# A change to a kernel

A Trainium2 kernel in raw Bass. Each change is traced through the code before it is run; then its result is given, and at the end why.

## The inputs

From the reference program:

~~~python
D_MODEL = 1024
BATCH = 1
SEQ = 512
DEPTH = 1
SB_HEADS = 8
SB_HEAD_DIM = 64
SB_WIDTH = SB_HEADS * SB_HEAD_DIM
SB_BLOCK = 128
GLA_HEADS = 4
GLA_DK = 64
GLA_DV = 128
GLA_KW = GLA_HEADS * GLA_DK
GLA_VW = GLA_HEADS * GLA_DV
GLA_RANK = 16
GLA_TAU = 16.0
GLA_CHUNK = 64
D_FF = 2816
CONV_WIDTH = 3
EPS = 1e-6
IN_SIZES = (SB_WIDTH, SB_WIDTH, SB_WIDTH,
            GLA_KW, GLA_KW, GLA_VW, GLA_VW,
            GLA_RANK,
            D_MODEL, D_MODEL)
IN_TOTAL = sum(IN_SIZES)
DEPTH_2 = 2
N_MIXERS = 2
N_A_LAYERS = (DEPTH_2 + 1) // 2
N_B_LAYERS = DEPTH_2 // 2
CHUNK = 128
GATE_WIDTH = D_MODEL
GATE_GROUPS = 8
GATE_GROUP_DIM = GATE_WIDTH // GATE_GROUPS
WINDOW_DILATIONS = ((128, 1), (512, 4), (2048, 16))
N_DIL_GROUPS = len(WINDOW_DILATIONS)
ATT_HEADS = 8
HEAD_DIM = 64
ATT_WIDTH = ATT_HEADS * HEAD_DIM
N_BUCKETS = 32
MAX_EXACT = N_BUCKETS // 2
REL_MAX_DISTANCE = max(w for w, _ in WINDOW_DILATIONS)
D_FF_2 = 4 * D_MODEL
NEG_INF = -1e30
def setup_inputs(seed=0):
    out = dict(first_inputs(seed))
    for name, value in second_inputs(seed + 1).items():
        if name != "x":
            out[name + "_2"] = value
    return out
def setup_inputs(seed=0):
    import zlib
    import numpy as np
    out = dict(_drawn_inputs(seed))
    spreads = {}
    factors = {'b_gate': 8.0,
     'b_alpha': 2.968,
     'gla_norm_g': 6.777,
     'norm_ffn_g': 3.176,
     'conv_b': 8.0,
     'a_ln_g_2': 2.889,
     'a_ln_b_2': 7.053}
    for name, (base, spread) in spreads.items():
        noise = np.random.default_rng([zlib.crc32(name.encode()), seed]).standard_normal(out[name].shape)
        drawn = base * np.exp(spread * noise) if base else spread * noise
        out[name] = __import__('jax').numpy.asarray(drawn.astype(out[name].dtype))
    for name, factor in factors.items():
        out[name] = (out[name] * factor).astype(out[name].dtype)
    return out
~~~

## The kernel

This version passes the check below. Parts that the changes do not touch are left out, as marked.

~~~python
import math
from contextlib import ExitStack
import numpy as np
import concourse.bass as bass
from concourse import mybir
F32 = mybir.dt.float32
F32R = mybir.dt.float32r
ALU = mybir.AluOpType
ACT = mybir.ActivationFunctionType
AX = mybir.AxisListType.X
P = 128
T = 512
# ... lines 13 to 37 left out
GLA_UNITS = [e for e in GLA_PLAN if e[0] in ("q", "k", "va", "vb", "gate")]
N_GLA, N_SB = len(GLA_UNITS), 24
SB_R, SB_G, SB_Q, SB_V, SB_PAIR = 3, 4, 6, 8, 6
STREAM = [("ga", 1), ("gla", N_GLA), ("sb", N_SB), ("branch", 8), ("wout", 8), ("ffin", 2 * KF), ("ffout", 3 * KD),
          ("cgv", 8), ("cgu", 8), ("cgout", 8),
          ("up00", 16), ("down00", 16), ("up01", 16), ("down01", 16),
          ("dil", 36), ("dilout", 4),
          ("up10", 16), ("down10", 16), ("up11", 16), ("down11", 16)]
U0 = {}
NU = 0
for _name, _n in STREAM:
    U0[_name] = NU
    NU += _n
A0 = {}
NA = 0
for _name, _n in [("ga", 1), ("gla", N_GLA), ("sb", N_SB), ("branch", 16), ("wout", 8), ("ffin", 2 * KF), ("ffout", 8),
                  ("cgu", 8), ("cgout", 8), ("up00", 16), ("down00", 8), ("up01", 16), ("down01", 8),
                  ("dil", 36), ("dilout", 12), ("up10", 16), ("down10", 8), ("up11", 16), ("down11", 8)]:
    A0[_name] = NA
    NA += _n
X_SPLITS = ["wout", "ffout", "cgout", "down01", "dilout"]
SQUARES = ["start", "wout", "ffout", "cgout", "down01", "dilout", "down11"]
NORMS = [n for n in SQUARES if n != "ffout"]
X0 = {n: KD * (i + 1) for i, n in enumerate(X_SPLITS)}
S0 = {n: KD * (i + (i > SQUARES.index("ffout"))) for i, n in enumerate(SQUARES)}
N0 = {n: i for i, n in enumerate(NORMS)}
R0 = {}
_n = 0
for _name, _c in [("ogla", 4), ("osb", 4), ("y", 8), ("ffin", KF), ("v", 4), ("ug", 8), ("up00", 16), ("up01", 16),
                  ("dilo", 4), ("up10", 16), ("up11", 16)]:
    R0[_name] = _n
    _n += _c
G_MIX, G_FFN, G_FIN, G_MIX2, G_MLP2, G_FIN2, G_BG = 0, 1, 2, 3, 5, 7, 8
C_CONV = 80
C_BA = C_CONV + 4 * KF
C_GG = C_BA + 2
C_LNG = C_GG + 4
C_LNB = C_LNG + KD
NP = C_LNB + KD
G_X1 = -(-NP // KD)
G_C1 = G_X1 + 1
START_BANKS = {1: 2, 2: 3}
WARM = 3
START_WEIGHTS = {0: 0, 1: 1}
BRANCH_BANKS = (0, 5, 6, 1)
CG_BANKS = (2, 3, 4, 5), (0, 1, 2, 3)
CGU_BANKS = (6, 7)
SPATIAL_BEHIND = {3: (0,), 4: (1, 2), 5: (3, 4), 6: (5, 6), 7: (7,)}
CO = {0: 0, 1: 512, 3: 896, 2: 1024}
ZO = {3: 0, 2: 512, 0: 896, 1: 1024}
CW = 1280
LOGIT = 512
DEN, NMAX, ROW = 2 * DH, 2 * DH + 2, 2 * DH + 4
TICKS = 4
STEPS = 32
DIL_UNITS = 36
LOGITS_AT, TURN_AT, SUMS_AT = {}, {}, {}
V_TURN_AT, V_SPLIT_AT = {}, {}
RESCALE_AT, WEIGHTS_AT = {}, {}
for _p in range(4):
    _d, _l = TICKS * (9 * _p + 6) - 1, TICKS * (9 * _p + 9)
    for _s in range(4):
        _n = 8 * _p + _s
        LOGITS_AT[_d + 3 * _s], TURN_AT[_d + 3 * _s + 2], SUMS_AT[_d + 3 * _s + 5] = _n, _n, _n
        _n += 4
        if _p < 3:
            LOGITS_AT[_l + 5 * _s + 1], TURN_AT[_l + 5 * _s + 3], SUMS_AT[_l + 5 * _s + 5] = _n, _n, _n
        else:
            LOGITS_AT[_l + (-2, -1, 1, 2)[_s]], TURN_AT[_l + (0, 1, 3, 4)[_s]], SUMS_AT[_l + 2 + _s] = _n, _n, _n
    for _o in range(3):
        _k = TICKS * (9 * _p + 3 * (_o + 1))
        V_TURN_AT[_k + (1 if _k < TICKS * DIL_UNITS else 0)] = 3 * _p + _o
# ... lines 110 to 115 stand in the diff
OUT_HI_AT = {148: 0, 150: 1, 151: 2}
OUT_LO_AT = {149: 0, 150: 1}
PART_BANKS = {4: 7, 5: 3, 6: 4, 7: 5}
LAST_PARTS = (0, 1, 4, 5, 2, 6, 3, 7)
UP_BANKS = {0: 2, 1: 6, 4: 3, 5: 4}
UP_FIRST, UP_PAIR = 8, 3
THIRD_BANK = 3
DIL_BANK = 4
OUT_BANKS = (2, 3)
LAST_TICK = TICKS * DIL_UNITS + KD + 1
HEAD_ROWS = slice(0, 64), slice(64, 128)
def step_of(n):
    return n // 8, n // 4 % 2, n % 4
def at(base, i=None, step=0):
    return base if i is None else i * step + base
class Chain:
    def __init__(self, eng, sem):
        self.eng, self.sem, self.n, self.i, self.step = eng, sem, 0, None, 0
    def __call__(self, ins):
        self.n += 1
        ins.then_inc(self.sem, 1)
        self.eng.wait_ge(self.sem, at(self.n, self.i, self.step))
    def loop(self, i, step, start=0):
        self.n -= start * step
        self.i, self.step, self.first = i, step, self.n
    def end(self, turns):
        assert self.n == self.first + self.step, (self.n - self.first, self.step)
        self.n = self.first + self.step * turns
        self.i = None
def build(nc, wst, xT, prm, cst, wup, wsT, bs, rb, onehot, fdram, out):
    es = ExitStack()
    with es:
        def sb(name, shape, dt=F32, st=es):
            return st.enter_context(nc.sbuf_tensor(name, shape, dt))
        def sem(name):
            return es.enter_context(nc.semaphore(name))
        raw = sb("raw", [P, 2, UT * P])
        whi = sb("whi", [P, SLOTS, UT * P], F32R)
        wlo = sb("wlo", [P, SLOTS, UT * P], F32R)
        h = sb("h", [P, KD, T])
        xhi = sb("xhi", [P, KD, T], F32R)
        xlo = sb("xlo", [P, KD, T], F32R)
        par = sb("par", [P, 224])
        con = sb("con", [P, 2, P])
        ident, ones = con[:, 0, :], con[:, 1, :]
        onesr = sb("onesr", [P, P], F32R)
        rbc = sb("rbc", [P, T])
        with ExitStack() as m1:
            osr = sb("osr", [P, 4, T], F32R, m1)
        with ExitStack() as m1:
            ssr = sb("ssr", [P, 2, T], F32R, m1)
        sq = sb("sq", [P, 2, T])
        rtmp = sb("rtmp", [P, T])
        ssum = sb("ssum", [P, T])
        few = sb("few", [P, 32])
        eps, eps2, rtok, rtk = few[:, 0:1], few[:, 1:2], few[:, 4:8], few[:, 8:16]
        PS = es.enter_context(nc.psum_tensor("ps", [P, 8 * T], F32))
        def bank(b, n=1):
            return PS[:, b * T:(b + n) * T]
        with ExitStack() as m1:
            o_gla = sb("o_gla", [P, 4, T], F32, m1)
            with ExitStack() as m:
                sq8 = sb("sq8", [P, KD, T], F32, m)
            gate_a = sb("gate_a", [P, KD, T], F32, m1)
            with ExitStack() as m:
                ga = sb("ga", [16, T], F32, m)
                wu = sb("wu", [16, 2 * P], F32, m)
                smask = sb("smask", [P, T], F32, m)
                gf = sb("gf", [P, 4, T], F32, m)
                gst = sb("gst", [P, 8, P], F32, m)
                gatt = sb("gatt", [P, 2, T], F32, m)
                gt = sb("gt", [P, 8, T], F32, m)
# ... lines 188 to 211 left out
            gs = sb("gs", [P, T], F32, m)
            ssum2 = sb("ssum2", [P, T], F32, m)
        with ExitStack() as m:
            wsr = sb("wsr", [P, 2, KD, P], F32R, m)
            wsf = sb("wsf", [P, KD, P], F32, m)
            bsb = sb("bsb", [P, KD, P], F32, m)
            rtm = sb("rtm", [P, 2, T], F32, m)
            vt = sb("vt", [P, NT, D], F32, m)
            vr = sb("vr", [P, 2, NT, D], F32R, m)
            ugh = sb("ugh", [P, KD, T], F32R, m)
            with ExitStack() as m2:
                uf = sb("uf", [P, KD, T], F32, m2)
            ugl = sb("ugl", [P, KD, T], F32R, m)
            st6 = sb("st6", [P, NT, 2, 6], F32, m)
            mv = sb("mv", [P, NT, 4], F32, m)
        with ExitStack() as m:
            mh = sb("mh", [P, 2, 16, T], F32R, m)
            mr = sb("mr", [P, 2, T], F32, m)
            ms = sb("ms", [P, 2, T], F32, m)
        with ExitStack() as m:
            oA = sb("oA", [P, NT, 4, ROW], F32, m)
            oB = sb("oB", [P, NT, 4, ROW], F32, m)
            oP = sb("oP", [P, NT, 4, ROW], F32, m)
            dqk = sb("dqk", [P, 3, 4, T], F32R, m)
            dvt = sb("dvt", [P, 3, 2, T], F32R, m)
            mtmp = sb("mtmp", [P, 2, T], F32, m)
            dvf = sb("dvf", [P, T], F32, m)
            dl = sb("dl", [P, 2, 2, 256], F32, m)
            cAB = sb("cAB", [P, 4, NT, 4, 2], F32, m)
            sb("behind_mlp", [P, 36 * T - 3 * NT * 4 * ROW - 23 * T - NT * 32], F32, m)
            with ExitStack() as m2:
                bias_a = sb("bias_a", [P, 4, LOGIT], F32, m2)
            orm = sb("orm", [P, 2, 2, T], F32R, m)
            bias_b = sb("bias_b", [P, 4, LOGIT], F32, m)
            dp = sb("dp", [P, 2, 2, 256], F32, m)
            dpt = sb("dpt", [P, 2, 2, 512], F32R, m)
            fsb = dp[0:8, :, :, :].rearrange("p a b c -> p (a b c)")
            with ExitStack() as m2:
                ohs = sb("ohs", [33, 24 + 4 * 256], F32, m2)
            oro = sb("oro", [P, 2, T], F32R, m)
            orr = [oro, orm[:, 0, :, :], orm[:, 1, :, :], dqk[:, 1, 0:2, :]]
        def gate(f):
            return gate_a[:, f, :] if f < KD else gate_b[:, f - KD, :]
        def ogla_pair(k):
            if k < 2:
                return sqk[:, 2 * k, :], sqk[:, 2 * k + 1, :]
            return osr[:, 2 * (k - 2), :], osr[:, 2 * (k - 2) + 1, :]
        def stick(x):
            return stk[:, x, :]
        def keep(x):
            return stk[:, 3 + x, :]
        def stick_and_keep(x, c):
            return stk[:, x:x + 4:3, c]
        def weights_pair(x):
            return (sw[:, 2, :], sw[:, 5, :]) if x == 0 else (sw[:, 3, :], sw[:, 4, :])
        def turned_bank(p, x):
            return bank(5, 3) if x and p < 3 else bank(2, 3)
        def products_bank(p):
            return bank(2 if p < 3 else 7)
        def bias_of(p):
            return (bias_a if p < 2 else bias_b)[:, 2 * (p % 2):2 * (p % 2) + 2, :]
        def part_bank(m):
            return bank(PART_BANKS.get(m, (A0["dilout"] + m) % 2))
        def up_bank(m):
            return bank(UP_BANKS.get(m, (A0["up10"] + m) % 2))
        def half_cols(half):
            return slice(half * T // 2, (half + 1) * T // 2)
        def half_bank(half):
            return bank((A0["down11"] + KD - 1 + half) % 2)[:, 0:T // 2]
        def half_tiles(half):
            return range(half * NT // 2, (half + 1) * NT // 2)
        def out_pair(j):
# ... lines 284 to 289 stand in the diff
        def step_out(n):
            p, part, t = step_of(n)
            o = oA[:, t, p, 0:DEN] if part else oB[:, 3 - t, p, 0:DEN]
            return o.rearrange("p (x d) -> p x d", x=2)
        def first_col(n):
            return P if step_of(n)[1:] == (1, 0) else 0
        def weigh(eng, p, parts):
            return [eng.tensor_tensor(o, o, cAB[:, k, :, p, :].unsqueeze(3).to_broadcast([P, NT, 2, DH]), ALU.mult)
                    for k, o in ((k, tile[:, :, p, 0:DEN].rearrange("p t (x d) -> p t x d", d=DH)) for k, tile in parts)]
        def hl(tile, k):
            return tile[:, 0, k, :], tile[:, 1, k, :]
        s_raw = [sem("raw0_loaded"), sem("raw1_loaded")]
        s_hi = sem("unit_hi_done")
        s_split = sem("unit_split_done")
        s_unit = sem("unit_multiplied")
        s_par = sem("params_loaded")
        s_h0 = [sem(f"h{m}_loaded") for m in range(KD)]
        s_pin = sem("decay_inputs_loaded")
        s_con = sem("constants_made")
        s_wz = sem("warm_up_zeroed")
        s_cst = sem("constants_loaded")
        s_free = sem("acc_bank_free")
        s_xhi = sem("x_hi_done")
        s_x = sem("x_split_done")
        s_sqd = sem("square_done")
        s_ss = sem("square_summed")
        s_ssp = sem("square_sums_split")
        s_nmm = sem("mean_square_multiplied")
        s_nsq = sem("rms_done")
        s_rb = sem("inverse_rms_done")
        s_rbb = sem("inverse_rms_spread")
        s_r = sem("operand_split_done")
        s_dch = sem("vector_chain")
        s_ach = sem("scalar_chain")
        s_pch = sem("pool_chain")
        s_gat = sem("gla_scores_copied")
        s_gdm = sem("decay_multiplied")
        s_gdc = sem("decay_vector_done")
        s_gad = sem("decay_scalar_done")
        s_gdn = sem("gla_outputs_normed")
        s_yad = sem("branches_added")
        s_lnd = sem("v_normalized")
        s_svz = sem("sb_values_zeroed")
        s_srs = sem("sb_restarts_made")
        s_gpe = sem("gla_multiplied")
        s_gdv = sem("gla_vector_done")
        s_gac = sem("gla_scalar_done")
        s_gpo = sem("gla_masked")
        s_sqk = sem("sb_qk_split")
        s_spe = sem("sb_multiplied")
        s_svs = sem("sb_values_split")
        s_sbk = sem("sb_stick_and_keep_done")
        s_sgs = sem("sb_gate_sigmoid_done")
        s_spo = sem("sb_masked")
        s_swt = sem("sb_weights_done")
        s_swh = sem("sb_weights_hi_done")
        s_swl = sem("sb_weights_split")
        s_sob = sem("sb_output_copied")
        s_sig = sem("gate_sigmoid_done")
        s_cv = sem("conv_done")
        s_ge = sem("gelu_done")
        s_gns = sem("gain_products_done")
        s_gnc = sem("gain_roots_done")
        s_cts = sem("token_sums_multiplied")
        s_ctr = sem("token_rms_done")
        s_ctk = sem("token_inverse_rms_done")
        s_csp = sem("token_inverse_rms_spread")
        s_h2 = sem("first_block_normed")
        s_cac = sem("v_gelu_done")
        s_agg = sem("v_statistics_done")
        s_lns = sem("v_deviation_done")
        s_vhi = sem("v_hi_done")
# ... lines 362 to 378 left out
        s_dlo = sem("dilated_logits_multiplied")
# ... lines 380 to 389 left out
        s_dad = sem("dilated_bias_added")
# ... lines 391 to 406 left out
        def mm3_heads(pe, heads, first, done=()):
            for i, (a, b) in enumerate(((0, 0), (1, 0), (0, 1))):
                for x, (o, w, v) in enumerate(heads):
                    ins = pe.matmul(o, w[a], v[b], start=first and i == 0, stop=i == 2, skip_group_check=True)
# ... lines 411 to 435 left out
        def _(pe):
# ... lines 437 to 477 left out
            def loop(name, turns, nu, groups, xs, made, count, before=None, done=0, early=0, own=None):
# ... lines 479 to 482 left out
                elif early:
# ... lines 484 to 538 left out
            def states(p):
                pe.wait_ge(s_gdv, 1 + 8 * p + 3)
                for x in range(2):
                    for n in range(7):
                        r = slice(64 * (n % 2), 64 * (n % 2) + 64)
                        c = slice((n // 2) * P, (n // 2 + 1) * P)
                        ins = mm3(pe, sbank(x, n),
                                  (gtok[r, 0, c], gtok[r, 1, c]), (gtok[r, 2 + 2 * x, c], gtok[r, 3 + 2 * x, c]),
                                  n < 2, True, skip_group_check=True)
                    ins.then_inc(s_gpe, 1)
            def outputs(p, q):
                if q < 2:
                    pe.wait_ge(s_gdv, 1 + 8 * p + 5 + q)
                    for t in range(NT):
                        c = slice(t * P, (t + 1) * P)
                        mm3(pe, bank(5 + q)[:, c], (gtok[:, 2 + 2 * q, c], gtok[:, 3 + 2 * q, c]),
                            (gatr[:, 2 * q, c], gatr[:, 2 * q + 1, c]), t == 0, True, skip_group_check=True)
                for n in {2: range(1, 5), 3: range(5, 8)}.get(q, ()):
# ... lines 557 to 564 left out
            for what, p in GLA_PLAN:
                if (what, p) in GLA_UNITS:
# ... lines 567 to 573 left out
                    elif n:
                        dense(U0["gla"] + n, A0["gla"] + n, full(1), x_tile, tick=tick)
                elif what == "decay":
                    decay(p)
                elif what == "turn":
                    turn(p)
                elif what == "states":
                    states(p)
                elif what == "norms":
# ... lines 583 to 595 left out
            for p in range(4):
# ... lines 597 to 614 left out
                def products(p=p):
                    pe.wait_ge(s_swl, 2 * p + 2)
                    for x in range(2):
                        w_hi, w_lo = weights_pair(x)
                        for c in range(NT):
                            cols = slice(CO[c], CO[c] + T - P * c)
                            ins = mm3(pe, products_bank(p)[:, c * P:], (svp[:, 0, x, c, :], svp[:, 1, x, c, :]), (w_hi[:, cols], w_lo[:, cols]),
                                      x == 0 and c == 0, True, skip_group_check=True)
# ... lines 623 to 663 left out
            def token_sums():
                pe.wait_ge(s_ss, S0["ffout"] + 2 * KD)
                for n, src in enumerate((ssum2, ssum)):
                    for t in range(NT):
                        ins = pe.matmul(bank(7)[:, NT * n + t:NT * n + t + 1], src[:, t * P:(t + 1) * P], ones[:, 0:1],
                                        start=n == 0 and t == 0, stop=True, skip_group_check=True)
                ins.then_inc(s_cts, 1)
            def spread():
                pe.wait_ge(s_ctk, 1)
                for n in range(2):
                    for t in range(NT):
                        ins = pe.matmul(bank(7 - n)[:, t * P:(t + 1) * P], rtk[:, NT * n + t:NT * n + t + 1].to_broadcast([P, P]), ident,
                                        start=t == 0, stop=True, skip_group_check=True)
                ins.then_inc(s_csp, 1)
            def positions_mixed(g):
# ... lines 679 to 684 left out
                for t in range(NT):
                    ins = mm3(pe, bank(2 + g % 4)[:, t * P:(t + 1) * P], (vr[:, 0, t, g * P:(g + 1) * P], vr[:, 1, t, g * P:(g + 1) * P]),
                              (wsr[:, 0, g, :], wsr[:, 1, g, :]), t == 0, True, skip_group_check=True)
# ... lines 688 to 709 left out
                        spread()
            pe.wait_ge(s_wsr, 1)
            pe.wait_ge(s_cac, 4)
            for n in range(2):
                ins = over_partitions(bank(4 + n), wsr[:, 0, 4 * n:4 * n + 4, :], wsr[:, 1, 4 * n:4 * n + 4, :])
            ins.then_inc(s_wsm, 1)
            pe.wait_ge(s_h2, KD)
            for m in range(KD):
                dense(U0["cgu"] + m, A0["cgu"] + m, full(1), x_tile, banks=CGU_BANKS)
                for g in SPATIAL_BEHIND.get(m, ()):
                    positions_mixed(g)
            loop("cgout", 2, 4, full(4), lambda k: (ugh[:, k, :], ugl[:, k, :]), s_r, R0["ug"], early=6)
            def bias_rows():
                pe.wait_ge(s_dld, 32)
                pe.wait_ge(s_bdv, 1)
                for g in range(4):
                    grp = max(0, g - 1)
                    ins = pe.matmul(bank(2 + g // 2)[0:8, (g % 2) * 256:(g % 2) * 256 + 256], ohs[:, 8 * grp:8 * grp + 8],
                                    ohs[:, 24 + g * 256:24 + (g + 1) * 256], start=g % 2 == 0, stop=True, skip_group_check=True)
                ins.then_inc(s_bmm, 1)
            def mlp(layer, before):
                m_t = lambda k: hl(mh, k)
                for half in range(2):
                    loop(f"up{layer}{half}", 4, 4, full(4), x_tile, s_x, X0[before], None if half else before,
                         0 if half or layer == 0 else UP_FIRST)
                    if layer == 0 and half == 0:
                        bias_rows()
                    groups = [[(2 * m + k // UT, k % UT, k) for k in range(16)] for m in range(4)]
                    if layer and half:
                        last_down(groups, m_t)
                    else:
                        loop(f"down{layer}{half}", 2, 8, groups, m_t, s_r, R0[f"up{layer}{half}"])
            def last_sums(half):
                tiles = half_tiles(half)
                for part, (made, count, src) in enumerate(((s_ss, S0["down11"] + KD - 1, ssum),
                                                           (s_sqd, S0["down11"] + KD + half, sq[:, (KD - 1) % 2, :]))):
                    pe.wait_ge(made, count)
                    for t in tiles:
                        ins = pe.matmul(bank(7)[:, t:t + 1], src[:, t * P:(t + 1) * P], ones[:, 0:1], start=part == 0 and t == tiles[0],
                                        stop=part == 1, skip_group_check=True)
                ins.then_inc(s_nmm, 1)
            def last_spread(half):
                tiles = half_tiles(half)
                pe.wait_ge(s_rb, N0["down11"] + 1 + half)
                for t in tiles:
                    ins = pe.matmul(bank(6)[:, t * P:(t + 1) * P], rtok[:, t:t + 1].to_broadcast([P, P]), ident, start=t == tiles[0],
                                    stop=True, skip_group_check=True)
                ins.then_inc(s_rbb, 1)
            def last_down(groups, xs):
                u, a = U0["down11"], A0["down11"]
                dense(u, a, groups[:1], fresh(xs, s_r, R0["up11"]))
                dense(u, a + 1, groups[1:], xs)
                dense(u + 8, a + 4, groups[:3], xs)
                acc_wait(a + KD - 1)
                for half in range(2):
                    if half:
                        pe.wait_ge(s_free, a + KD - 1)
                    for k in range(2 * UT):
                        n = u + 14 + k // UT
                        if half == 0 and k % UT == 0:
                            unit_ready(n)
                        ins = mm3(pe, half_bank(half), w_tile(n % SLOTS, k % UT), [x[:, half_cols(half)] for x in xs(k)],
                                  k == 0, k == 2 * UT - 1)
                        if half and k == 4:
                            last_sums(0)
                        if half and k == 9:
                            last_spread(0)
                    ins.then_inc(s_half, 1)
                last_sums(1)
                last_spread(1)
            mlp(0, "cgout")
            def logits(n):
# ... lines 782 to 788 stand in the diff
                    c = slice(T - (t + 1) * P, T - t * P)
                    k0 = (t - 1) * P if t else 0
                    blocks = [(2, c, slice(k0, (t + 1) * P), slice(0 if t else P, 2 * P))]
                else:
                    blocks = [(o, slice((3 - t) * P, (4 - t) * P), slice(t, T, 4), slice(o * P, (o + 1) * P)) for o in range(2)]
# ... lines 794 to 801 stand in the diff
                if n >= 2:
                    pe.wait_ge(s_dsp, n - 1)
                for x in range(2):
                    for j in range(first_col(n) // P, 2):
                        c = slice(j * P, (j + 1) * P)
                        ins = pe.transpose(step_bank(n)[:, x, c], dp[:, n % 2, x, c], ident)
                ins.then_inc(s_dtr, 1)
            def sums(n):
                p, part, t = step_of(n)
                pe.wait_ge(s_dsp, n + 1)
                if n % 4 == 0:
                    pe.wait_ge(s_dvs, 3 * p + (3 if part else 2))
                if n:
                    pe.wait_ge(s_dof, n)
                start = True
                for x in range(2):
                    for j in range(first_col(n) // P, 2):
                        o, kt = (2, t - 1 + j) if part else (j, t)
                        v = slice(kt * P + 64 * x, kt * P + 64 * x + 64)
                        c = slice(x * 256 + j * P, x * 256 + (j + 1) * P)
                        both = bank(6)[:, x * P:(x + 1) * P].rearrange("p (h d) -> p h d", h=2)
                        pe.matmul(both, dpt[:, n % 2, 0, c], dvt[:, o, :, v], start=start, stop=False, skip_group_check=True)
                        ins = pe.matmul(both[:, 0, :], dpt[:, n % 2, 1, c], dvt[:, o, 0, v], start=False, stop=True,
                                        skip_group_check=True)
                        start = False
                ins.then_inc(s_dpv, 1)
            def v_turned(v):
                pe.wait_ge(s_free, A0["dil"] + 3 * (v + 1))
                if v:
                    pe.wait_ge(s_dvs, v)
                if v in (5, 8, 11):
                    pe.wait_ge(s_r, R0["dilo"] + v // 3)
                for t in range(NT):
                    src = dvf[:, t * P:(t + 1) * P] if v % 3 == 2 else dvf[:, t::4]
                    ins = pe.transpose(bank(7)[:, t * P:(t + 1) * P], src, ident)
                ins.then_inc(s_dtv, 1)
            def out_part(m):
                if m == 0:
                    pe.wait_ge(s_r, R0["dilo"] + 3)
                if m < 4:
                    acc_wait(A0["dilout"] + m)
                if m == 4:
                    pe.wait_ge(s_dvs, 12)
                if m == 5:
                    pe.wait_ge(s_dad, STEPS)
                if m == 6:
                    pe.wait_ge(s_dsp, STEPS)
                for k in range(3):
                    u, f = U0["dilout"] + (3 * m + k) // UT, (3 * m + k) % UT
                    if k == 0 or f == 0:
                        unit_ready(u)
                    ins = mm3(pe, part_bank(m), w_tile(u % SLOTS, f), out_pair(k), k == 0, k == 2 and m < 4)
                    if f == UT - 1:
                        ins.then_inc(s_unit, 1)
                if m < 4:
                    ins.then_inc(s_dop, 1)
            def outputs_turned(j, b):
                for t in range(NT):
                    ins = pe.transpose(bank(b)[:, t * P:(t + 1) * P], oA[:, t, j, 0:DEN], ident)
                ins.then_inc(s_otr, 1)
            def attend(tick):
                if tick in SUMS_AT:
# ... lines 864 to 871 stand in the diff
                if tick in PART_AT:
                    out_part(PART_AT[tick])
                if tick in V_TURN_AT:
                    v_turned(V_TURN_AT[tick])
                if tick in OUT_TURN_AT:
                    j = OUT_TURN_AT[tick]
                    pe.wait_ge(s_pmr, j + 1)
                    pe.wait_ge(s_dvs, 3 * j + 5)
                    outputs_turned(j, 7)
            for k in range(36):
                xs = x_tile if k else fresh(x_tile, s_x, X0["down01"])
                own = dict(banks=(DIL_BANK,) * 2, free=True) if k == 2 else {}
                dense(U0["dil"] + k, A0["dil"] + k, full(1), xs, tick=lambda q: attend(TICKS * k + q), **own)
                if k == 0:
                    norm("down01")
            for tick in range(TICKS * 36, LAST_TICK):
                attend(tick)
            pe.wait_ge(s_r, R0["up10"])
            u = U0["dilout"] + 3
            unit_ready(u)
            for m in LAST_PARTS:
                if m < 4:
                    acc_wait(A0["dilout"] + 4 + m)
                ins = mm3(pe, part_bank(m), w_tile(u % SLOTS, m), out_pair(3), m < 4, True)
                ins.then_inc(s_dop if m != LAST_PARTS[-1] else s_unit, 1)
            def first_up_units():
                u, a = U0["up10"], A0["up10"]
                def tile(j, k):
                    ins = mm3(pe, up_bank(j), w_tile((u + j) % SLOTS, k), x_tile(k), k == 0, k == KD - 1)
                    if k == KD - 1:
                        ins.then_inc(s_unit, 1)
                unit_ready(u + 1)
                for k in range(KD):
                    pe.wait_ge(s_x, X0["dilout"] + k + 1)
                    for j in range(2 if k < UP_PAIR else 3):
                        tile(j, k)
                    if k == UP_PAIR - 1:
                        unit_ready(u + 2)
                        pe.wait_ge(s_free, A0["dilout"] + 8)
                        for kk in range(UP_PAIR):
                            tile(2, kk)
                norm("dilout")
                for j in range(3, UP_FIRST):
                    unit_ready(u + j)
                    if j >= 6:
                        pe.wait_ge(s_free, a + j - 3)
                    for k in range(KD):
                        tile(j, k)
            first_up_units()
            mlp(1, "dilout")
        @block.scalar
        def _(act):
            chain = Chain(act, s_ach)
            def hi(u, i=None, s=0):
                n = u + LOOK
                if n >= NU:
                    return
                act.wait_ge(s_raw[n % 2], at(16 * (n // 2 + 1), i, 8 * s))
                if n >= SLOTS:
                    act.wait_ge(s_unit, at(n - SLOTS + 1, i, s))
                act.activation(whi[:, n % SLOTS, :], raw[:, n % 2, :], ACT.Copy).then_inc(s_hi, 1)
            def x_hi(m, xn, g, sn, i=None, s=0, mi=None):
                hm = h[:, m, :]
                if sn >= 2:
                    act.wait_ge(s_ss, at(sn - 1, i, s))
                if g is not None:
                    act.activation(xhi[:, m, :], hm, ACT.Copy, scale=par[:, 8 * g + m:8 * g + m + 1] if mi is None else
                                   par[:, bass.ds(mi + 8 * g, 1)]).then_inc(s_xhi, 1)
                elif i is not None:
                    act.wait_ge(s_h0[0], 16)
                act.activation(sq[:, sn % 2, :], hm, ACT.Square).then_inc(s_sqd, 1)
            def rms(name):
# ... lines 944 to 970 left out
            for what, p in GLA_PLAN:
                if (what, p) in GLA_UNITS:
                    hi(U0["gla"] + GLA_UNITS.index((what, p)))
                elif what == "decay":
# ... lines 975 to 981 left out
                elif what == "cumulate":
# ... lines 983 to 988 left out
                elif what == "norms":
# ... lines 990 to 1092 left out
            def mlp(layer, g):
                for half in range(2):
# ... lines 1095 to 1117 left out
                    elif layer == 0:
# ... lines 1119 to 1146 left out
            def attend(tick):
# ... lines 1148 to 1161 left out
                if tick in LOGITS_AT:
                    n = LOGITS_AT[tick]
# ... lines 1164 to 1191 left out
        def _(dve):
# ... lines 1193 to 1273 left out
            for what, p in DVE_GLA_PLAN:
                E = 11 * p
                if (what, p) in GLA_UNITS:
# ... lines 1277 to 1279 left out
                    rows(U0["gla"] + n, A0["gla"] + n, dst, b=START_BANKS.get(n))
                elif what == "cumulate":
# ... lines 1282 to 1293 left out
                elif what == "scale":
# ... lines 1295 to 1301 left out
                elif what == "turn":
# ... lines 1303 to 1308 left out
                elif what == "states":
# ... lines 1310 to 1323 left out
                elif what == "normed":
# ... lines 1325 to 1539 left out
            for m in range(2, KD):
# ... lines 1541 to 1543 left out
                for g in SPATIAL_BEHIND.get(m, ()):
# ... lines 1545 to 1548 left out
            def mlp(layer, g):
                for half in range(2):
# ... lines 1551 to 1586 left out
                    elif layer == 0:
# ... lines 1588 to 1593 left out
                            hm = h[:, m, :]
                            dve.tensor_tensor(hm, hm, bank((A0[dn] + m) % 2), ALU.add).then_inc(s_free, 1)
                if layer == 0:
                    sums_split("down01")
                    inverse_rms("down01")
            def residual_x(dn, g, name):
                residual(dn, 2, 8, 4, g)
            dve.memset(ohs[32:33, 0:24], NEG).then_inc(s_bdv, 1)
            mlp(0, G_MIX2 + 1)
            def out_of_bank(k):
                p, o, j = k // 9, k // 3 % 3, k % 3
                u, a = U0["dil"] + k, A0["dil"] + k
                if j == 2:
                    rows(u, a, dvf[:, :], b=DIL_BANK if k == 2 else None)
                    return
                dve.wait_ge(s_unit, u + 1)
                dst = mtmp[:, j, :]
                back, acc, r = dst if j else dst[:, ::-1], bank(a % 2), rbc[:, :]
                if j == 0 and o < 2:
                    back = dst.rearrange("p (r q) -> p q r", r=4)[:, ::-1, ::-1]
                    acc, r = (v.rearrange("p (q r) -> p q r", r=4) for v in (acc, r))
                dve.scalar_tensor_tensor(back, acc, DH ** -0.5 if j == 0 else 1.0, r, ALU.mult,
                                         ALU.mult).then_inc(s_free, 1)
                dve.wait_ge(s_free, a + 1)
                if p and j == 0:
                    dve.wait_ge(s_dlo, 8 * p - (4 if o < 2 else 0))
                split(dqk[:, o, 2 * j, :], dqk[:, o, 2 * j + 1, :], dst, s_dqk)
            def rescale(p):
                dve.wait_ge(s_perm, 64 * (p + 1))
                dve.wait_ge(s_dlg, 8 * p + 8)
                nA, nB = oA[:, :, p, NMAX:ROW], oP[:, :, p, NMAX:ROW]
                chain(dve.tensor_tensor(cAB[:, 0, :, p, :], nA, nB, ALU.min))
                chain(dve.tensor_tensor(cAB[:, 1, :, p, :], cAB[:, 0, :, p, :], nA, ALU.subtract))
                dve.tensor_tensor(cAB[:, 2, :, p, :], cAB[:, 0, :, p, :], nB, ALU.subtract).then_inc(s_min, 1)
            def weights(p):
                c1, c2, c3 = (cAB[:, k, :, p, :] for k in (1, 2, 3))
                dA, dB = oA[:, :, p, DEN:NMAX], oP[:, :, p, DEN:NMAX]
                dve.wait_ge(s_mex, p + 1)
                dve.wait_ge(s_dac, 8 * p + 8)
                chain(dve.tensor_tensor(dA, dA, c1, ALU.mult))
                chain(dve.tensor_tensor(dB, dB, c2, ALU.mult))
                chain(dve.tensor_tensor(dA, dA, dB, ALU.add))
                chain(dve.reciprocal(c3, dA))
                chain(dve.tensor_tensor(c1, c1, c3, ALU.mult))
                dve.tensor_tensor(c2, c2, c3, ALU.mult).then_inc(s_fac, 1)
                if p == 3:
                    dve.wait_ge(s_fac, 4)
                    dve.wait_ge(s_dof, STEPS)
                    chain(weigh(dve, 3, [(1, oA), (2, oP)])[1])
                    dve.tensor_tensor(oA[:, :, 3, 0:DEN], oA[:, :, 3, 0:DEN], oP[:, :, 3, 0:DEN], ALU.add).then_inc(s_mrg, 1)
            def add_part(m, part):
                if part == 0:
                    dve.wait_ge(s_dop, m + 1)
                elif m != LAST_PARTS[-1]:
                    dve.wait_ge(s_dop, 4 + LAST_PARTS.index(m) + 1)
                else:
                    dve.wait_ge(s_unit, U0["dilout"] + 4)
                if part and m == 0:
                    dve.wait_ge(s_free, A0["dilout"] + 4)
                dve.tensor_tensor(h[:, m, :], h[:, m, :], part_bank(m), ALU.add).then_inc(s_free, 1)
            def outputs_split(j, b):
                dve.wait_ge(s_otr, j + 1)
                b3 = bank(b).rearrange("p (t q) -> p t q", q=P)[:, :, ::-1]
                o_hi, o_lo = (o.rearrange("p (t q) -> p t q", q=P) for o in out_pair(j))
                split(o_hi, o_lo, b3, s_r)
            def probs_lo(n):
                c0 = first_col(n)
                hi3, lo3 = (dpt[:, n % 2, part, :].rearrange("p (x c) -> p x c", x=2) for part in range(2))
                dve.wait_ge(s_dhi, n + 1)
                dve.tensor_tensor(lo3[:, :, c0:], step_bank(n)[:, :, c0:], hi3[:, :, c0:].bitcast(F32),
                                  ALU.subtract).then_inc(s_dsp, 1)
            def logits_masked(n):
                p, part, t = step_of(n)
# ... lines 1667 to 1674 stand in the diff
                                  ALU.add).then_inc(s_dad, 1)
                dve.wait_ge(s_dad, n + 1)
                dve.tensor_reduce(o[:, tt, p, NMAX:ROW], dl[:, n % 2, :, c0:], AX, ALU.max, negate=True).then_inc(s_dlg, 1)
            def attend(tick):
                if tick in OUT_LO_AT:
                    lo(U0["dilout"] + OUT_LO_AT[tick])
                if PART_AT.get(tick - 1, 4) < 4:
                    add_part(PART_AT[tick - 1], 0)
                if tick in SUMS_AT:
                    n = SUMS_AT[tick]
                    dve.wait_ge(s_dco, n + 1)
                    dve.tensor_tensor(step_out(n), sum_halves()[1], step_out(n), ALU.add).then_inc(s_dof, 1)
                if tick in LOGITS_AT:
                    logits_masked(LOGITS_AT[tick])
                if tick in TURN_AT:
                    probs_lo(TURN_AT[tick])
                if tick in V_SPLIT_AT:
                    v = V_SPLIT_AT[tick]
                    dve.wait_ge(s_dtv, v + 1)
                    if v >= 3:
                        dve.wait_ge(s_dpv, 8 * (v // 3) - (4 if v % 3 < 2 else 0))
                    split(dvt[:, v % 3, 0, :], dvt[:, v % 3, 1, :], bank(7), s_dvs)
                if tick in OUT_SPLIT_AT:
                    outputs_split(OUT_SPLIT_AT[tick], 7)
                if tick in RESCALE_AT:
                    rescale(RESCALE_AT[tick])
                if tick in WEIGHTS_AT:
                    weights(WEIGHTS_AT[tick])
            dve.wait_ge(s_bld, 128)
            for tick in range(LAST_TICK):
                k, q = tick // TICKS, tick % TICKS
                late = q == 0 and tick in LOGITS_AT
                if q == 0 and 0 < k <= 36 and not late:
                    out_of_bank(k - 1)
                if q == 1 and k < 36:
                    lo(U0["dil"] + k)
                attend(tick)
                if late and k <= 36:
                    out_of_bank(k - 1)
                if tick == 150:
                    outputs_split(3, 2)
            lo(U0["dilout"] + 2)
            add_part(0, 1)
            for m in range(KD):
                if m < KD - 1:
                    add_part(m + 1, 1)
                x_lo(m, X0["dilout"] + m, G_MLP2 + 1)
                if m == 2:
                    lo(U0["dilout"] + 3)
            lo(U0["up10"])
            sums_split("dilout")
            lo(U0["up10"] + 1)
            inverse_rms("dilout")
            mlp(1, None)
            def last_add(half):
                hm = h[:, KD - 1, half_cols(half)]
                dve.wait_ge(s_half, half + 1)
                dve.tensor_tensor(hm, hm, half_bank(half), ALU.add).then_inc(s_free, 1)
            def last_inverse(half):
                t = half_tiles(half)
                dve.wait_ge(s_nsq, N0["down11"] + 1 + half)
                dve.reciprocal(rtok[:, t[0]:t[-1] + 1], rtok[:, t[0]:t[-1] + 1]).then_inc(s_rb, 1)
            def last_normed(half, tiles):
                c = half_cols(half)
                dve.wait_ge(s_rbb, half + 1)
                for m in tiles:
                    dve.scalar_tensor_tensor(h[:, m, c], h[:, m, c], par[:, 8 * G_FIN2 + m:8 * G_FIN2 + m + 1], bank(6)[:, c],
                                             ALU.mult, ALU.mult).then_inc(s_fin, 1)
            last_add(0)
            last_inverse(0)
            last_normed(0, range(6))
            last_add(1)
# ... lines 1747 to 1888 left out
def kernel(**inputs):
    import concourse.bacc as bacc
    from concourse.bass_utils import run_bass_kernel_spmd
    a = {k: np.asarray(v) for k, v in inputs.items()}
# ... lines 1893 to 1903 left out
    arrays = {k: np.ascontiguousarray(v) for k, v in arrays.items()}
    nc = bacc.Bacc("TRN2", target_bir_lowering=False, num_devices=1)
    args = [nc.dram_tensor(n, v.shape, mybir.dt.from_np(v.dtype), kind="ExternalInput").ap() for n, v in arrays.items()]
# ... lines 1907 to 1912 left out
~~~

## The check

Each version is built for the chip and then run in the instruction-level simulator with its race detector on. The run must end, and the outputs must be finite and agree with the reference within bounds. A version can fail by a data race, a semaphore race, a deadlock, NaN or inf, wrong values, a read of memory that it has not written, or a refusal by the build. The simulator fills memory that was never written with NaN and refuses most reads of bytes that still belong to an earlier tile.

## Change 1, to the kernel above

~~~diff
--- before.py
+++ after.py
@@ -110,6 +110,13 @@
         V_SPLIT_AT[_k + (2 if _k < TICKS * DIL_UNITS else 0)] = 3 * _p + _o
     RESCALE_AT[_l + (18 if _p < 3 else 4)] = _p
     WEIGHTS_AT[_l + (19 if _p < 3 else 5)] = _p
+PAIRED = STEPS - 4
+MULTIPLIED_AT = {}
+for _t, _n in LOGITS_AT.items():
+    if _n >= PAIRED:
+        MULTIPLIED_AT[_t] = (_n,)
+    elif _n % 2 == 0:
+        MULTIPLIED_AT[_t - 1] = (_n, _n + 1)
 OUT_TURN_AT = {64: 0, 100: 1, 137: 2}
 OUT_SPLIT_AT = {65: 0, 101: 1, 138: 2}
 PART_AT = {TICKS * DIL_UNITS + _m: _m for _m in range(8)}
@@ -284,6 +291,10 @@
             return orr[j][:, 0, :], orr[j][:, 1, :]
         def step_bank(n):
             return bank(4 + n % 2).rearrange("p (x c) -> p x c", x=2)
+        def logit_half(n):
+            return bank(2, 2).rearrange("p (x h c) -> p x h c", x=2, h=2)[:, :, n % 2, :]
+        def bank_logits_done(n):
+            return n + 1 if n >= PAIRED else n - n % 2 + 2
         def sum_halves():
             both = bank(6)[:, 0:2 * P].rearrange("p (x h d) -> p x h d", x=2, h=2)
             return both[:, :, 0, :], both[:, :, 1, :]
@@ -782,7 +793,7 @@
                 p, part, t = step_of(n)
                 if n % 4 == 0:
                     pe.wait_ge(s_dqk, 6 * p + (6 if part else 4))
-                if n:
+                if n % 2 == 0 and n or n > PAIRED:
                     pe.wait_ge(s_dad, n)
                 rows = [slice(0, 64), slice(64, 128)]
                 if part:
@@ -794,8 +805,8 @@
                 for i, (o, q, k, c) in enumerate(blocks):
                     for a, b in ((0, 2), (1, 2), (0, 3)):
                         for x, r in enumerate(rows):
-                            ins = pe.matmul(bank(2 + x)[:, c], dqk[r, o, a, q], dqk[r, o, b, k], start=i == 0 and (a, b) == (0, 2),
-                                            stop=b == 3, skip_group_check=True)
+                            ins = pe.matmul(logit_half(n)[:, x, c], dqk[r, o, a, q], dqk[r, o, b, k],
+                                            start=n % 2 == 0 and i == 0 and (a, b) == (0, 2), stop=b == 3, skip_group_check=True)
                 ins.then_inc(s_dlo, 1)
             def turned(n):
                 pe.wait_ge(s_dac, n + 1)
@@ -864,8 +875,8 @@
                     sums(SUMS_AT[tick])
                 if tick in TURN_AT:
                     turned(TURN_AT[tick])
-                if tick in LOGITS_AT:
-                    logits(LOGITS_AT[tick])
+                for n in MULTIPLIED_AT.get(tick, ()):
+                    logits(n)
                 if tick == TICKS * DIL_UNITS + 7:
                     pe.wait_ge(s_mrg, 1)
                     outputs_turned(3, 2)
@@ -1667,8 +1678,8 @@
                 o, tt = (oA, t) if part else (oB, 3 - t)
                 c0 = first_col(n)
                 b0 = 0 if part else 256
-                z = bank(2, 2).rearrange("p (x c) -> p x c", x=2)
-                dve.wait_ge(s_dlo, n + 1)
+                z = logit_half(n)
+                dve.wait_ge(s_dlo, bank_logits_done(n))
                 if n >= 2:
                     dve.wait_ge(s_dac, n - 1)
                 dve.tensor_tensor(dl[:, n % 2, :, c0:], z[:, :, c0:256], bias_of(p)[:, :, b0 + c0:b0 + 256],
~~~

### Trace

1. The hunks, in order.
 - Schedule: adds `PAIRED` = 28 and `MULTIPLIED_AT`, a PE tick table derived from `LOGITS_AT`.
 - Helpers: `logit_half(n)` is a [P, 2, 256] view of banks 2 and 3; `bank_logits_done(n)` is a target on `s_dlo`.
 - `logits`, wait: the `s_dad` wait stays only for even n above 0 and for n > 28.
 - `logits`, matmul: the output moves to `logit_half(n)`, and `start` is limited to even n.
 - PE `attend`: the call goes through `MULTIPLIED_AT`.
 - DVE `logits_masked`: z becomes `logit_half(n)`, and the `s_dlo` wait uses the new target.

2. The tick tables by hand. For p=0, `_d`=23 and `_l`=36, so `LOGITS_AT` has n=0..3 at 23, 26, 29, 32 and n=4..7 at 37, 42, 47, 52. The PE pairs are (0,1) at 22, (2,3) at 28, (4,5) at 36 and (6,7) at 46. For p=1 they are 58, 64, 72, 82; for p=2 they are 94, 100, 108, 118; for p=3 the first part gives (24,25) at 130 and (26,27) at 136. Steps 28..31 keep 142, 143, 145, 146. No two keys coincide, each n from 0 to 31 appears once, and the order is ascending. `s_dlo` therefore still counts n+1 after step n.

3. Geometry of `logit_half`. `bank(2, 2)` is 1024 fp32 columns, and "(x h c)" has strides 512, 256, 1. So x chooses bank 2+x and n%2 chooses the half. Could the two heads now write one bank? The operands `dqk[r, ...]` sit in rows 0-63 and 64-127, which are different row tiles. The Trainium skill's PSUM page warns that TensorE writes from different row tiles to one bank × quadrant collide. Here x=0 writes only bank 2 and x=1 only bank 3, for even and odd n alike. x is the outer dimension, so that hazard stays out. Each output stays in one bank: 256 columns at offset 0 or 256.

4. Accumulation bits. For n=0, the first matmul per x has `start` true and clears the bits of the whole bank over the written quadrants. It writes columns 0-127; the (1,2) and (0,3) products add; block o=1 finds clear bits in columns 128-255 and overwrites. For n=1, no matmul has `start`. Its columns 256-511 were cleared by n=0's start, and n=0 wrote only below 256. Its first write overwrites and the next two add. Had n=1 kept a start, it would only have cleared n=0's finished bits; without one, nothing stale enters.
 A masked step: n=4 is part 1, t=0, and writes only columns 128-255; `first_col(4)`=128 makes the reader skip the rest. n=5 has t=1 and writes 256 columns of the second half. Last pair: n=30 starts and clears both halves, then n=31 overwrites the upper one.

5. Does anything set the upper half's bits between the even and odd step? Pairs are back to back in `for n in MULTIPLIED_AT.get(tick, ())`. The single steps leave a gap: 28 at 142, 29 at 143, 30 at 145, 31 at 146. In between, PE may run `turned` on banks 4/5, `sums` on bank 6, `v_turned` on bank 7, and `out_part(0)` and `out_part(1)` on banks 0/1. `out_part(5)` uses bank 3 at tick 149, behind `pe.wait_ge(s_dad, STEPS)`; `outputs_turned(3, 2)` comes at 151 behind `s_mrg`. Banks 2 and 3 are untouched through step 31.

6. PE against DVE on a bank. The halves share a bank, so disjoint columns do not protect them: the page requires ordering by bank × quadrant. Can DVE read half 0 while PE writes half 1? `bank_logits_done(0)` = 2 and `bank_logits_done(1)` = 2; for n=26 and 27 both are 28. DVE begins only after the pair is complete. For n=28 the target is 29, and PE's step 29 waits `s_dad` ≥ 29, thus after DVE's read of step 28. Step 30 waits 30, step 31 waits 31.
 In the opposite direction, step 2 waits `s_dad` ≥ 2, so both reads of pair (0,1) are finished; step 28 waits 28. The condition `n % 2 == 0 and n or n > PAIRED` gives no wait for n=0, as before, and none for n=1, whose bank is not yet released to DVE. Every handover has its wait.

7. Inputs moved earlier. Step 1 now runs at 22, step 5 at 36. Steps with n%4==0 wait on `s_dqk` 6p+4 or 6p+6, and the odd step follows on the same queue, using the same o values. The producer for part 0 is `out_of_bank(9p+4)` at DVE tick 36p+20; for part 1 it is `out_of_bank(9p+7)` at 36p+32. Both precede the PE ticks 36p+22 and 36p+36.
 Overwriting `dqk`: k=9 waits `s_dlo` ≥ 4 and k=15 waits ≥ 8. The count's meaning is unchanged and it arrives sooner.

8. Deadlock. Does an odd step pulled forward make a cycle? PE pair (2,3) at 28 needs `s_dad` 2, from DVE tick 26; DVE there needs `s_dlo` 2, from PE tick 22. PE (4,5) at 36 needs `s_dad` 4 from DVE tick 32 and `s_dqk` 6 from `out_of_bank(7)`, which at tick 32 is `late` and follows `logits_masked(3)`; that one needs `s_dlo` 4, from PE tick 28. PE 72 needs DVE 68, likewise late; PE 136 needs `s_dad` 26 from DVE 134, which needs `s_dlo` 26 from PE 130. PE 142 needs `s_dad` 28 from DVE 140, and `out_of_bank(34)` after it.
 The moved call also passes `sums` or `turned` of the following tick, for example `sums(3)` at 37. Step 4 needs `logits_masked(3)`, which waits `s_dac` ≥ 2, the exponentials of steps 0 and 1; `sums(3)` is not in that chain. All these dependencies point to earlier ticks. The ACT part of `attend` is left out, but no wait printed here asks more of it than before.

9. First use of banks 2/3. `bias_rows` writes rows 0:8 of them earlier. Its reader is in left-out lines; step 0 has the same `s_dqk` ≥ 4 gate as before, and moves by one PE tick only. The upper halves written by `bias_rows` are cleared by step 0's start, whose scope was the whole bank already.

10. Operand legality: z[:, :, c0:256] is a PSUM view with strides 512 and 1, fp32, the only PSUM tensor input of the add. The next reader uses `dl`, whose two slots still have `s_dac` ≥ n-1 in front. Nothing here offends an engine rule.

11. Weighing. The riskiest new access is the odd step's unstarted write into the upper half of a bank that DVE also reads. It is closed by `dve.wait_ge(s_dlo, bank_logits_done(n))` for pairs and by the `n > PAIRED` wait for singles, and its bits by the even step's start. What remains is some unseen ACT line touching banks 2 or 3. The forecast is that this version passes.

Verdict before the run: it passes the check (chance of passing: 93 in 100).

### Result

The version passed the check. It also gave the right result on a Trainium2 chip.

## Why change 1 passed

A near version failed with a data race:

~~~text
PsumBankConflict: PSUM bank conflict (core 0): DVE READ(ps) and the earlier PE WRITE(ps) both use PSUM bank 2, partitions 0-31, and nothing orders them: the earlier instruction is PE instruction #5951 and engine DVE is only synchronized with PE instructions through #5940.
Prior Instruction I-5434 :  PE Matmult out=[dt.float32@ps_set+1408:[[4096, 128], [1, 128]]] in=[dt.float32r@dqk_set+3585:[[6144, 64], [4, 128]], dt.float32r@dqk_set+2304:[[6144, 64], [1, 128]]] start_tensor_calc=False stop_tensor_calc=True tile_size=(64, 128) tile_position=(0, 0) 
[cut]
~~~

From that version to this one:

~~~diff
--- before.py
+++ after.py
@@ -111,4 +111,11 @@
     RESCALE_AT[_l + (18 if _p < 3 else 4)] = _p
     WEIGHTS_AT[_l + (19 if _p < 3 else 5)] = _p
+PAIRED = STEPS - 4
+MULTIPLIED_AT = {}
+for _t, _n in LOGITS_AT.items():
+    if _n >= PAIRED:
+        MULTIPLIED_AT[_t] = (_n,)
+    elif _n % 2 == 0:
+        MULTIPLIED_AT[_t - 1] = (_n, _n + 1)
 OUT_TURN_AT = {64: 0, 100: 1, 137: 2}
 OUT_SPLIT_AT = {65: 0, 101: 1, 138: 2}
@@ -287,4 +294,6 @@
         def logit_half(n):
             return bank(2, 2).rearrange("p (x h c) -> p x h c", x=2, h=2)[:, :, n % 2, :]
+        def bank_logits_done(n):
+            return n + 1 if n >= PAIRED else n - n % 2 + 2
         def sum_halves():
             both = bank(6)[:, 0:2 * P].rearrange("p (x h d) -> p x h d", x=2, h=2)
@@ -785,5 +794,5 @@
                 if n % 4 == 0:
                     pe.wait_ge(s_dqk, 6 * p + (6 if part else 4))
-                if n and n % 2 == 0:
+                if n % 2 == 0 and n or n > PAIRED:
                     pe.wait_ge(s_dad, n)
                 rows = [slice(0, 64), slice(64, 128)]
@@ -867,7 +876,6 @@
                 if tick in TURN_AT:
                     turned(TURN_AT[tick])
-                if tick in LOGITS_AT and LOGITS_AT[tick] % 2 == 0:
-                    for n in range(2):
-                        logits(LOGITS_AT[tick] + n)
+                for n in MULTIPLIED_AT.get(tick, ()):
+                    logits(n)
                 if tick == TICKS * DIL_UNITS + 7:
                     pe.wait_ge(s_mrg, 1)
@@ -1672,5 +1680,5 @@
                 b0 = 0 if part else 256
                 z = logit_half(n)
-                dve.wait_ge(s_dlo, n + 1)
+                dve.wait_ge(s_dlo, bank_logits_done(n))
                 if n >= 2:
                     dve.wait_ge(s_dac, n - 1)
~~~

The risky place is the bank shared by an even and an odd step. `logit_half(n)` puts both in banks 2 and 3, so DVE reading the even half while PE writes the odd half touches one bank in different columns. The Trainium skill's PSUM page says disjoint columns of one bank × quadrant still collide.

The near version waited `dve.wait_ge(s_dlo, n + 1)`, so reading even step n did not wait for step n + 1. Its message shows this: the PE write is at `ps_set+1408`, which is 1024 + 256 + 128, the upper half of bank 2. The offsets 2304 and 3585 give o=1, t=1, an odd part-0 step, with no `start`. DVE was synchronized only through #5940, before #5951. The DVE instruction is not printed, so the even step's masking add is likely.

Here `bank_logits_done` gives 2 for both n=0 and n=1, and 28 for both 26 and 27, so DVE starts after the pair. Steps 28 to 31 run singly: DVE waits n + 1, and PE waits `s_dad` ≥ n, under `n % 2 == 0 and n or n > PAIRED`. Before the next pair the even wait closes the other direction. The even step's `start` clears the bank's bits, so the odd step overwrites first and then adds.

The trace in hindsight. The forecast was right. Step 6 decided it: targets 2 and 2, then 28 and 28, and singles handed over by `s_dad`. Step 8 is thin: it says the call passes `sums` or `turned` "of the following tick", yet odd step 1 moves from tick 26 to 22 and so also passes `turned(0)` at 25. Its chains recount correctly. Steps 8 and 9 rested partly on left-out lines: the ACT part of `attend` and the reader of `bias_rows`. The pass shows no fault there in the simulator, and the chip run gave the right result.

To carry over. When two pipeline steps are packed into halves of one PSUM bank, check that the reader of the first half waits for the writer of the second, or that this writer waits for that reader, since the conflict goes by bank × quadrant; also check that neither step clears the bits while the other is still accumulating.
